# A change to a kernel

A Trainium2 kernel in Tile. Each change is traced through the code before it is run; then its result is given, and at the end why.

## The inputs

From the reference program:

~~~python
D_MODEL = 1024
BATCH = 1
SEQ = 1024
DEPTH = 1
CHUNK = 64
D_MIX = D_MODEL
N_GROUPS = 4
GW = D_MIX // N_GROUPS
HEAD_DIM = 64
N_HEADS_GROUP = GW // HEAD_DIM
ATTN_LEFT_CHUNKS = 8
N_BAND = ATTN_LEFT_CHUNKS + 1
REL_CLIP = 256
ATTN_SCALE = HEAD_DIM ** -0.5
NEG_INF = -1e30
RWKV_W_RANK = 32
RWKV_A_RANK = 32
RWKV_G_RANK = 64
RWKV_GN_EPS = HEAD_DIM * 1e-5
LRU_CONV = 4
LRU_C = 8.0
LRU_BLOCKS = N_HEADS_GROUP
LRU_BLOCK_DIM = GW // LRU_BLOCKS
ATTN_COLS = 3 * GW
HGRN_COLS = 4 * GW
RWKV_COLS = 3 * GW + RWKV_W_RANK + RWKV_A_RANK + RWKV_G_RANK
LRU_COLS = 2 * GW
D_IN = ATTN_COLS + HGRN_COLS + RWKV_COLS + LRU_COLS
MLP_HIDDEN = 4 * D_MODEL
RMS_EPS = 1e-6
kernel_name = 'hybrid_chunk_causal_block'
~~~

## The kernel

This version passes the check below. Parts that the changes do not touch are left out, as marked.

~~~python
import math
from contextlib import ExitStack
import concourse.bass as bass
import concourse.tile as tile
from concourse import mybir
from concourse._compat import with_exitstack
F32 = mybir.dt.float32
F32R = mybir.dt.float32r
BF16 = mybir.dt.bfloat16
I32 = mybir.dt.int32
AF = mybir.ActivationFunctionType
ALU = mybir.AluOpType
AX = mybir.AxisListType
MULT, ADD, SUB, MAX, MIN = ALU.mult, ALU.add, ALU.subtract, ALU.max, ALU.min
PSUM = bass.MemoryType.PSUM
DRAM = bass.MemoryType.DRAM
P = 128
D = 1024
SEQ = 1024
TH = 512
NK = 8
NHID = 32
NA, NB, NC, ND = 16, 11, 6, 3
NHI, NLO = 8, 9
PB = {"fm": 2, "pa": 2, "py": 1, "ph": 1}
CH = 64
RMS_EPS = 1e-6
GN_EPS = 64 * 1e-5
GELU_C = math.sqrt(2.0 / math.pi)
DECAY_C = math.exp(-0.5)
PRIO_UP = 200
NFILL = 4
NWR, NHL, NHO, NS1, NHL2, NHL3, NHO2, NR2, NXR, NJ = 4, 6, 2, 6, 12, 2, 6, 8, 4, 2
KORD = ((0, 1, 2, 3, 4, 5, 6, 7), (4, 5, 6, 7, 2, 3, 0, 1))
PO0 = (("fm", "fm", "pa", "pa"), ("fm", "fm", "pa", "pa"))
PO1 = (("fm", "fm", "pa", "pa"), ("py", "fm", "pa", "ph"))
NQ = NHID // 4
NTAIL = 2
ORDER = ("RALH", "RHAL")
PRIO = {"p1": 130, "R1": 200, "Rs00": 535, "Ah30": 730, "Rs11": 30, "Hq0": 400, "Ah11": 400, "At1": 400,
# ... lines 41 to 44 left out
LEVELS = (32, 16, 8, 4, 2, 1)
VEC = {}
# ... lines 47 to 51 left out
NVEC = _n
W_LO, W_K, W_R, W_V = 2560, 2048, 1792, 2304
H_Q, H_F, H_I, H_G = 768, 1024, 1280, 1536
A_Q, A_K, A_V = 0, 256, 512
L_X, L_G = 2688, 2944
def win_groups():
    fm = [W_LO, W_K, W_K + P, W_R, W_R + P, W_V, W_V + P, H_F, H_F + P, H_Q, H_Q + P]
    out = [(c, P) for c in fm]
    out += [(H_I, 256), (H_G, 256)]
    out += [(c, P) for c in (A_K, A_K + P, A_Q, A_Q + P)]
    out += [(A_V, 256)]
    out += [(c, P) for c in (L_X, L_X + P, L_G, L_G + P)]
    return out
@with_exitstack
def body(ctx: ExitStack, tc: tile.TileContext, A: dict, out: bass.AP, dbg=None, stop_after=None):
    nc = tc.nc
    V, S, G, T = nc.vector, nc.scalar, nc.gpsimd, nc.tensor
    const = ctx.enter_context(tc.tile_pool(name="const", bufs=1))
    dram = ctx.enter_context(tc.tile_pool(name="dram", bufs=1, space=DRAM))
    small = ctx.enter_context(tc.tile_pool(name="small", bufs=2))
    uid = [0]
    sec = ExitStack()
    def at(*key):
        sec.close()
        n = PRIO.get("".join(map(str, key)), 0)
        if n:
            sec.enter_context(tc.high_priority(offset=n))
    def nm(base):
        uid[0] += 1
        return f"{base}_{uid[0]}"
    def bank(name, tag="pa"):
        return psp.tile([P, 512], F32, tag=tag, name=nm(name), bufs=PB[tag])
    def bank2(name):
        return psp.tile([P, 2, 512], F32, tag="pb", name=nm(name), bufs=1)
    def load(name, shape, pool=const):
        t = pool.tile(shape, F32, tag=name, name=name)
        nc.sync.dma_start(t[:], A[name])
        return t
    vecs = const.tile([P, NVEC], F32, tag="vecs", name="vecs")
    ident = const.tile([P, P], F32, tag="ident", name="ident")
    ones = const.tile([P, P], F32, tag="ones", name="ones")
    G.memset(ones[:], 1.0)
    bcol = const.tile([P, 4], F32, tag="bcol", name="bcol")
    G.memset(bcol[:, 0:1], RMS_EPS)
    G.memset(bcol[:, 1:2], -math.log(2.0))
    G.memset(bcol[:, 2:3], 4.0 * RMS_EPS)
    G.memset(bcol[:, 3:4], GN_EPS)
    warm = const.tile([P, 1], F32, tag="warm", name="warm")
    S.activation(warm[:], bcol[:, 0:1], AF.Sqrt)
    B_EPS, B_LN, B_4EPS, B_GN = (bcol[:, i:i + 1] for i in range(4))
    def vec(name, i=0):
        c = VEC[name] + i
        return vecs[:, c:c + 1]
    consts = {}
    def load_consts():
        for name, shape in (("cmask", [P, 512]), ("masks", [P, 3 * CH]), ("bones", [P, 2]), ("rkw", [P, 4]),
                            ("lo2", [P, 256]), ("lnw", [P, 256]), ("lnb", [P, 256]), ("hnorm", [P, 256]),
                            ("lgate", [P, 512]), ("lam", [P, 2])):
            consts[name] = load(name, shape, keep)
        lm = ub("lm")[:, 0:6 * CH]
        nc.sync.dma_start(lm, A["lmask"])
        lm8 = keep.tile([P, 6 * CH], mybir.dt.uint8, tag="lm8", name="lm8")
        V.tensor_copy(lm8[:], lm)
        consts["lmask"] = lm8
        om = keep.tile([P, 25], F32, tag="om", name="om")
        V.tensor_scalar(om[:, 0:7], vecs[:, VEC["mu"]:VEC["mu"] + 7], -1.0, 1.0, MULT, ADD)
        V.tensor_scalar(om[:, 9:11], vecs[:, VEC["k_k"]:VEC["k_k"] + 2], -1.0, None, MULT)
        for i, name in ((13, "bx"), (15, "k_k"), (17, "k_a"), (21, "w0"), (23, "a0")):
            V.tensor_scalar(om[:, i:i + 2], vecs[:, VEC[name]:VEC[name] + 2], 0.5, None, MULT)
        V.tensor_scalar(om[:, 19:21], om[:, 17:19], -1.0, 1.0, MULT, ADD)
        consts["om"] = om
    def wraw(src):
        raw = wpool[0].tile([P, 1024], F32, tag="wr", name=nm("wr"), bufs=2)
        nc.sync.dma_start(raw[:], src)
        return raw
    def wload(src, eng=None):
        return wparts(wraw(src), eng)
    def wparts(raw, eng=None):
        wp = wpool[0]
        hi = wp.tile([P, 1024], F32R, tag="wh", name=nm("wh"))
        S.copy(hi[:], raw[:])
        lo = wp.tile([P, 1024], F32R, tag="wl", name=nm("wl"))
        V.tensor_tensor(lo[:], raw[:], hi[:].bitcast(F32), SUB)
        return hi, lo
    def split(eng_lo, hi, lo, src, scale=None):
        S.copy(hi, src)
        eng_lo.tensor_tensor(lo, src, hi.bitcast(F32), SUB)
    part1 = ctx.enter_context(ExitStack())
    wpool = [part1.enter_context(tc.tile_pool(name="wp", bufs=2))]
    psp_ = ctx.enter_context(ExitStack())
    psp = psp_.enter_context(tc.tile_pool(name="psp", bufs=1, space=PSUM))
    hp = part1.enter_context(tc.tile_pool(name="hp", bufs=8))
    ma = part1.enter_context(tc.tile_pool(name="ma", bufs=2))
    right = ctx.enter_context(ExitStack())
    keep = right.enter_context(tc.tile_pool(name="keep", bufs=1, side="right"))
    mx = right.enter_context(tc.tile_pool(name="mx", bufs=2, side="right"))
    def u(name, dt=F32):
        return ma.tile([P, 512], dt, tag="ua", name=nm(name), bufs=NA)
    def u3(name, w, dt=F32):
        return ma.tile([P, 512 // w, w], dt, tag="ua", name=nm(name), bufs=NA)
    def ub(name, dt=F32):
        return mx.tile([P, 512], dt, tag="ub", name=nm(name), bufs=NB)
    def uc(name, dt=F32):
        return mx.tile([P, 512], dt, tag="uc", name=nm(name), bufs=NC)
    def ud(name, dt=F32):
        return mx.tile([P, 512], dt, tag="ud", name=nm(name), bufs=ND)
    def ub3(name, w, dt=F32):
        return mx.tile([P, 512 // w, w], dt, tag="ub", name=nm(name), bufs=NB)
    def w4(name, shape):
        return mx.tile(shape, F32, tag="w4", name=nm(name), bufs=2)
    early = {}
    lastc = keep.tile([P, 7], F32, name="lastc")
    x3c = [keep.tile([P, 3], F32, name=f"x3c{j}") for j in range(2)]
    hlast = [keep.tile([P, 1], F32, name=f"hlast{j}") for j in range(2)]
    kk = [keep.tile([P, SEQ], F32, name=f"kk{j}") for j in range(2)]
    vv = keep.tile([P, NK, 256], F32, name="vv")
    sp8 = keep.tile([P, 4], F32, name="sp8")
    zqs = [keep.tile([P, 4, 2, CH], F32, name=f"zq{i}") for i in range(2)]
    rs_ = [keep.tile([P, 4], F32, name=f"rs{i}") for i in range(2)]
    rb_ = [keep.tile([P, TH], F32, name=f"rb{i}") for i in range(2)]
    Sbds = [keep.tile([P, 2, P], F32, name=f"Sbd{i}") for i in range(2)]
    hS = [keep.tile([P, CH], F32, name=f"hS{j}") for j in range(2)]
# ... lines 174 to 178 left out
    x1d = dram.tile([SEQ, D], F32, name="x1d")
    mixd = [dram.tile([NK, P, TH], F32, name=f"mixd{i}") for i in range(2)]
    def parts_in(hf, k, h):
        hi = hp.tile([P, TH], F32R, tag="hh", name=nm("hh"), bufs=NHI)
        S.mul(hi[:], h[:], vec("g_pre", k))
        lo = hp.tile([P, TH], F32R, tag="hl", name=nm("hl"), bufs=NLO)
        V.scalar_tensor_tensor(lo[:], h[:], vec("g_pre", k), hi[:].bitcast(F32), MULT, SUB)
        return hi, lo
    def xload(hf, k, tile):
        h = tile([P, TH], F32, name=nm("xT"))
        nc.sync.dma_start(h[:], A["xT"][:, k, hf * TH:(hf + 1) * TH])
        return h
    def inv_rms(pss, rs):
        S.activation(rs[:], pss, AF.Sqrt, bias=B_EPS, scale=1.0 / D)
        V.reciprocal(rs[:], rs[:])
    def spread(hf):
        rb = bank("rb")
        for t in range(4):
            dg = small.tile([P, P], F32, tag="pdg", name=nm("pdg"))
            V.tensor_scalar(dg[:], ident[:], rs_[hf][:, t:t + 1], None, MULT)
            T.matmul(rb[:, t * P:(t + 1) * P], ones[:], dg[:], start=True, stop=True)
        S.copy(rb_[hf][:], rb[:])
    def prep0():
        nc.sync.dma_start(vecs[:], A["vecs"])
        cols = W_LO, W_K
        hs, xs, ws = [], [], []
        for k in range(NK):
            xs.append(xload(0, k, lambda s, d, name: hp.tile(s, d, tag="hl", name=name, bufs=NLO)))
            if k < 2:
                ws.append(wraw(wsrc[cols[k]][0]))
        nc.sync.dma_start(ident[:], A["ident"])
        for k, h in enumerate(xs):
            hs.append(parts_in(0, k, h))
            if k < 2:
                early[cols[k]] = wparts(ws[k], (V, G)[k])
        stats(0)
        proj_pair(hs, *cols)
        spread(0)
        return hs
    def stats(hf):
        ss = small.tile([P, 4, 2], F32, tag="prs", name=nm("prs"))
        for t in range(4):
            for n in range(2):
                xt = ub("xsq")
                nc.sync.dma_start(xt[:], A["x"][hf * TH + t * P:hf * TH + (t + 1) * P, n * 512:(n + 1) * 512])
                S.activation(xt[:], xt[:], AF.Square, accum_out=ss[:, t, n:n + 1])
        V.tensor_tensor(rs_[hf][:], ss[:, :, 0], ss[:, :, 1], ADD)
        inv_rms(rs_[hf][:], rs_[hf])
    def prep1():
        hs = []
        for k in range(NK):
            h = xload(1, k, lambda s, d, name: hp.tile(s, d, tag="hl", name=name, bufs=NLO))
            hs.append(parts_in(1, k, h))
        return hs
    done = {}
    def proj_pair(hs, *cols):
        w = [early.pop(c) if c in early else wload(wsrc[c][0]) for c in cols]
        pss = [bank("fm", "fm") for _ in cols]
        for k in range(NK):
            for ps, (wh, wl) in zip(pss, w):
                mm_in(ps, wh, wl, hs, k)
        done.update(zip(cols, pss))
    def mm_in(ps, wh, wl, hs, k):
        hi, lo = hs[k]
        ks = slice(k * P, (k + 1) * P)
        T.matmul(ps[:], wh[:, ks], hi[:], start=(k == 0), stop=False, skip_group_check=True)
        T.matmul(ps[:], wl[:, ks], hi[:], start=False, stop=False, skip_group_check=True)
        T.matmul(ps[:], wh[:, ks], lo[:], start=False, stop=(k == NK - 1), skip_group_check=True)
    def proj_fm(hs, col):
        if col in done:
            return done.pop(col)
        wh, wl = wload(wsrc[col][0])
        ps = bank("fm", "fm")
        for k in range(NK):
            mm_in(ps, wh, wl, hs, k)
        return ps
    def proj_tm(hs, col):
        pss = [bank("tm", "fm") for _ in range(2)]
        for i, src in enumerate(wsrc[col]):
            wh, wl = wload(src)
            for t in range(4):
                tsl = slice(t * P, (t + 1) * P)
                o = pss[t // 2][:, 256 * (t % 2):256 * (t % 2) + 256]
                for kk in range(4):
# ... lines 263 to 265 left out
                    last = k == NK - 1
                    T.matmul(o, hi[:, tsl], wh[:, cs], start=(k == 0 and t % 2 == 0), stop=False, skip_group_check=True)
                    T.matmul(o, lo[:, tsl], wh[:, cs], start=False, stop=False, skip_group_check=True)
                    T.matmul(o, hi[:, tsl], wl[:, cs], start=False, stop=last, skip_group_check=True)
        return [pss[t // 2][:, 256 * (t % 2):256 * (t % 2) + 256] for t in range(4)]
    def c3(ap, t=CH):
        return ap.rearrange("p (c t) -> p c t", t=t)
    rw_state = {}
    def rwkv_shift(hf, ps, j, name):
        om = consts["om"]
        pc = u("pcs")
        V.tensor_tensor(pc[:], ps[:], rb_[hf][:], MULT)
        tmp = u("shtmp")
        S.activation(tmp[:], pc[:], AF.Identity, scale=om[:, j:j + 1])
        xs = u(name)
        V.scalar_tensor_tensor(xs[:, 1:TH], pc[:, 0:TH - 1], vec("mu", j), tmp[:, 1:TH], MULT, ADD)
        if hf == 0:
            V.tensor_copy(xs[:, 0:1], tmp[:, 0:1])
            V.tensor_copy(lastc[:, j:j + 1], pc[:, TH - 1:TH])
        else:
            V.scalar_tensor_tensor(xs[:, 0:1], lastc[:, j:j + 1], vec("mu", j), tmp[:, 0:1], MULT, ADD)
        return xs
    def rwkv(hf, hs):
# ... lines 289 to 297 left out
        al, be, kt, rt, vt = [], [], [], [], []
        pbon = bank("pbon")
        lam = small.tile([P, 2, 8], F32, tag="lam", name=nm("lam"))
        for j in range(2):
            at("Rs", j, hf)
            pw = bank("pw")
            T.matmul(pw[:], lo2[0:32, j * P:(j + 1) * P], lot[0:32, :], start=True, stop=True)
            sg = u("sg")
# ... lines 306 to 313 left out
            E = u("E")
# ... lines 315 to 333 left out
            n2 = small.tile([P, 8], F32, tag="n2", name=nm("n2"))
# ... lines 335 to 337 left out
            nb = u("nb")
            S.copy(nb[:].rearrange("p (n d) -> p n d", d=CH), n2[:].unsqueeze(2).to_broadcast([P, 8, CH]))
            for t in range(4):
                T.transpose(pnb[:, t * P:(t + 1) * P], nb[:, t * P:(t + 1) * P], ident[:])
# ... lines 342 to 356 left out
            v = rwkv_shift(hf, proj_fm(hs, W_V + j * P), 4 + j, "xv")
            pv = bank("pv")
            for t in range(4):
                T.transpose(pv[:, t * P:(t + 1) * P], v[:, t * P:(t + 1) * P], ident[:])
            vj = u3("vt", P)
            S.copy(vj[:], pv[:].rearrange("p (t f) -> p t f", f=P))
            vt.append(vj)
            al.append(al_)
            be.append(be_)
            kt.append(kt_)
            rt.append(rt_)
        bon = small.tile([P, 16], F32, tag="bon", name=nm("bon"))
        S.copy(bon[:], pbon[:, 0:16])
        QUADS = ((0, 0), (1, 1), (0, 1), (1, 0))
        def half(i):
            return slice(64 * i, 64 * i + 64)
        at("Rc", hf)
        Ld, Lo = u3("Ld", 32), u3("Lo", 32)
        plt = bank2("plt")
        for ti in range(4):
            for j in range(2):
                o = half(2 * ti + j)
                for p, cc in QUADS:
                    csl = half(2 * ti + cc)
                    T.matmul(plt[half(cc), p, o], be[j][half(p), csl], al[j][half(p), csl], start=True, stop=True)
        p4 = plt[:].rearrange("q p (n t) -> q p n t", t=CH)
        for b in range(4):
            r = slice(32 * b, 32 * b + 32)
            cc = 32 * (b % 2)
            S.copy(Ld[r].rearrange("q (p n) t -> q p n t", p=2), p4[r, :, :, cc:cc + 32])
        for c in range(2):
            r = slice(64 * c, 64 * c + 32)
            S.copy(Lo[r].rearrange("q (p n) t -> q p n t", p=2), p4[r, :, :, 32:64])
        at("Ri", hf)
        d1 = dram.tile([P, 16, 16], F32, tag="d1", name=nm("d1"), bufs=2)
        d2 = dram.tile([2, P, 16, 16], F32, tag="d2", name=nm("d2"), bufs=2)
# ... lines 393 to 404 left out
        XT = w4("XT", [P, 16, CH])
# ... lines 406 to 471 left out
        st = small.tile([P, 16, 6], F32, tag="st", name=nm("st"), bufs=1)
        mv = small.tile([P, 16, 2], F32, tag="mv", name=nm("mv"), bufs=1)
        for uu in range(2):
            for i in range(2):
# ... lines 476 to 499 left out
                Rs = mx.tile([P, 256], F32, tag="Rs", name=nm("Rs"), bufs=2)
                Us = mx.tile([P, 256], F32, tag="Us", name=nm("Us"), bufs=2)
# ... lines 502 to 509 left out
                for cc in range(2):
# ... lines 511 to 514 left out
                    if Sbd is not None:
# ... lines 516 to 520 left out
                        SL = mx.tile([P, 2, P], F32, tag="SL", name=nm("SL"), bufs=1)
# ... lines 522 to 560 left out
        rstd = small.tile([P, 16], F32, tag="grs", name=nm("grs"), bufs=1)
# ... lines 562 to 587 left out
    def to_mix(y, hf, f0, tile2k, ptag):
        for j in range(2):
            pm = bank("pm", ptag)
            for t in range(4):
                T.transpose(pm[:, t * P:(t + 1) * P], y[t // 2][:, t % 2, j * P:(j + 1) * P], ident[:])
            m = tile2k("mx")
            S.copy(m[:], pm[:])
            nc.sync.dma_start(mixd[hf][f0 + j], m[:])
    def hgrn(hf, hs):
        lmask = consts["lmask"][:]
        at("Hf", hf)
        fq, fs = [], []
        kp = mx.tile([P, 2, 512], F32, tag="kp", name=nm("kp"), bufs=1)
        for j in range(2):
            pf = proj_fm(hs, H_F + j * P)
            f = ub("f")
            V.tensor_tensor(f[:], pf[:], rb_[hf][:], MULT)
            S.activation(kp[:, j, :], f[:], AF.Abs)
            S.activation(kp[:, j, :], kp[:, j, :], AF.Exp, scale=-1.0)
            fs.append(f)
        S.activation(kp[:], kp[:], AF.Ln, bias=1.0)
        for j in range(2):
            f, key = fs[j], kp[:, j, :]
            lf = ub("lf")
            V.scalar_tensor_tensor(lf[:], f[:], 0.0, key, MIN, SUB)
            V.tensor_tensor(key, lf[:], f[:], SUB)
            S.activation(key, key, AF.Exp, bias=B_LN)
            cum = f
            V.tensor_tensor_scan(cum[:], consts["cmask"][:], lf[:], 0.0, MULT, ADD)
            fq.append((key, cum))
        at("Hq", hf)
        for j in range(2):
            pq = proj_fm(hs, H_Q + j * P)
            q = ub("q")
            V.tensor_tensor(q[:], pq[:], rb_[hf][:], MULT)
            q2 = ub("q2")
            S.activation(q2[:], q[:], AF.Tanh, scale=0.5)
            V.scalar_tensor_tensor(q2[:], q2[:], 1.0, q[:], ADD, MULT)
            fq[j] = (*fq[j], q2)
        at("Hv", hf)
        iv = [ub3("iv", P) for _ in range(2)]
        gg = [ub3("gg", P) for _ in range(2)]
        pi = proj_tm(hs, H_I)
        for t in range(4):
            for j in range(2):
                S.mul(iv[j][:, t, :], pi[t][:, j * P:(j + 1) * P], rs_[hf][:, t:t + 1])
        pg = proj_tm(hs, H_G)
        for t in range(4):
            th = ub("th")
            g = th[:, 256:512]
            S.mul(g, pg[t], rs_[hf][:, t:t + 1])
            S.activation(th[:, 0:256], g, AF.Tanh, scale=0.5)
            for j in range(2):
                js = slice(j * P, (j + 1) * P)
                V.scalar_tensor_tensor(gg[j][:, t, :], th[:, js], 1.0, g[:, js], ADD, MULT)
        for j in range(2):
            key, cum, q2 = fq[j]
            at("Hz", j, hf)
            G.tensor_tensor(gg[j][:], gg[j][:],
                            consts["hnorm"][:, j * P:(j + 1) * P].unsqueeze(1).to_broadcast([P, 4, P]), MULT)
            att = [ub3("att", P) for _ in range(2)]
            for p in range(2):
                G.memset(att[p][:], 0.0)
            for li, h in enumerate(LEVELS):
                v4 = lambda t: t.rearrange("p (b two h) -> p b two h", two=2, h=h)
                z = ub("z")
                z4 = v4(z[:])
                if h > 1:
                    c4 = v4(cum[:])
                    ref = c4[:, :, 0, h - 1:h].to_broadcast([P, TH // (2 * h), h])
                    G.tensor_tensor(z4[:, :, 1, :], c4[:, :, 1, :], ref, SUB)
                    G.tensor_tensor(z4[:, :, 0, :], ref, c4[:, :, 0, :], SUB)
                    S.activation(z[:], z[:], AF.Exp)
                    V.tensor_tensor(z4[:, :, 0, :], z4[:, :, 0, :], v4(key)[:, :, 0, :], MULT)
                else:
                    G.tensor_tensor(z4[:, :, 1, :], v4(cum[:])[:, :, 1, :], v4(cum[:])[:, :, 0, :], SUB)
                    S.activation(z4[:, :, 1, :], z4[:, :, 1, :], AF.Exp)
                    G.tensor_copy(z4[:, :, 0, :], v4(key)[:, :, 0, :])
                zq = zqs[li % 2]
                for p in range(2):
                    r = slice(64 * p, 64 * p + 64)
                    up = lambda t: t[r].rearrange("p (t b two h) -> p t b two h", t=4, two=2, h=h)[:, :, :, 1, :]
                    V.tensor_tensor(zq[r, :, p, :].rearrange("p t (b h) -> p t b h", h=h), up(z), up(q2), MULT)
                pz = bank("pz", "ph")
                for t in range(4):
                    T.matmul(pz[:, t * P:(t + 1) * P], z[:, t * P:(t + 1) * P], zq[:, t, :, :].rearrange("p a b -> p (a b)"), start=True, stop=True)
                for p in range(2):
                    V.copy_predicated(att[p][:].rearrange("p t (b two h) -> p t b two h", two=2, h=h)[:, :, :, 1, :],
                                      lmask[:, li * CH:(li + 1) * CH].rearrange("p (b h) -> p b h", h=h).unsqueeze(1)
                                      .to_broadcast([P, 4, CH // h, h]),
                                      pz[:].rearrange("p (t c b h) -> p t c b h", t=4, c=2, h=h)[:, :, p])
            dq = ub("dq")
            G.tensor_tensor(dq[:], q2[:], key, MULT)
            pdt = bank("pdt", "ph")
            for t in range(4):
                T.matmul(pdt[:, 2 * t:2 * t + 2], dq[:, t * P:(t + 1) * P], consts["bones"][:], start=True, stop=True)
            dots = small.tile([P, 4, 2], F32, tag="dots", name=nm("dots"))
            S.copy(dots[:], pdt[:, 0:8].rearrange("p (t h) -> p t h", h=2))
            at("Hs", j, hf)
            qe = ub("qe")
            S.activation(qe[:], cum[:], AF.Exp)
            lamz = small.tile([P, 8], F32, tag="lamz", name=nm("lamz"))
            qe3, c38 = c3(qe[:]), c3(cum[:])
            S.copy(lamz[:], qe3[:, :, CH - 1])
            V.tensor_tensor(qe[:], qe[:], q2[:], MULT)
            ke = ub("ke")
            G.tensor_tensor(c3(ke[:]), c38[:, :, CH - 1:CH].to_broadcast([P, 8, CH]), c38, SUB)
            S.activation(ke[:], ke[:], AF.Exp)
            V.tensor_tensor(ke[:], ke[:], key, MULT)
            pke = bank("pke", "ph")
            for t in range(4):
                T.transpose(pke[:, t * P:(t + 1) * P], ke[:, t * P:(t + 1) * P], ident[:])
            ket = ub3("ket", P)
            S.copy(ket[:], pke[:].rearrange("p (t f) -> p t f", f=P))
            sall = ub3("sall", CH)
            for cc in range(2):
                pin = bank("pin", "ph")
                r = slice(64 * cc, 64 * cc + 64)
                for t in range(4):
                    for p in range(2):
                        ps_ = slice(64 * p, 64 * p + 64)
                        T.matmul(pin[ps_, t * CH:(t + 1) * CH], ket[r, t, ps_], iv[j][r, t, ps_], start=True, stop=True)
                S.copy(sall[:, cc::2, :], pin[:, 0:256].rearrange("p (t v) -> p t v", v=CH))
            for c in range(8):
                if c or hf:
                    prev = hS[j][:] if c == 0 else sall[:, c - 1, :]
                    V.scalar_tensor_tensor(sall[:, c, :], prev, lamz[:, c:c + 1], sall[:, c, :], MULT, ADD)
            o = ub3("o", P)
            for p in range(2):
                po = bank("po", "ph")
                r = slice(64 * p, 64 * p + 64)
                for t in range(4):
                    T.matmul(po[:, t * CH:(t + 1) * CH], att[p][:, t, :], iv[j][:, t, r], start=(t == 0), stop=False,
                             skip_group_check=True)
                for c in range(8):
                    st_ = hS[j][r, :] if c == 0 else sall[r, c - 1, :]
                    if c == 0 and hf == 0:
                        continue
                    t, cc = c // 2, c % 2
                    T.matmul(po[64 * cc:64 * cc + 64, t * CH:(t + 1) * CH], qe[r, c * CH:(c + 1) * CH], st_,
                             start=False, stop=True, skip_group_check=True)
                G.tensor_tensor(o[:, :, r], iv[j][:, :, r], dots[:, :, p:p + 1].to_broadcast([P, 4, CH]), MULT)
                V.tensor_tensor(o[:, :, r], po[:, 0:256].rearrange("p (t v) -> p t v", v=CH), o[:, :, r], ADD)
            G.tensor_copy(hS[j][:], sall[:, 7, :])
            sq = ub("osq")
            S.activation(sq[:].rearrange("p (t f) -> p t f", f=P), o[:], AF.Square)
            ms = small.tile([P, 8], F32, tag="hms", name=nm("hms"))
            V.tensor_reduce(ms[:], sq[:].rearrange("p (n v) -> p n v", v=CH), AX.X, ADD)
            S.activation(ms[:], ms[:], AF.Sqrt, bias=B_4EPS, scale=4.0 / CH)
            V.reciprocal(ms[:], ms[:])
            o3 = o[:].rearrange("p t (h v) -> p (t h) v", v=CH)
            V.tensor_tensor(o3, o3, ms[:].unsqueeze(2).to_broadcast([P, 8, CH]), MULT)
            V.tensor_tensor(o[:], o[:], gg[j][:], MULT)
            if dbg:
                dbg(f"yb{hf}{j}", o)
            pm = bank("pm", "ph")
            for t in range(4):
                T.transpose(pm[:, t * P:(t + 1) * P], o[:, t, :], ident[:])
            m = ub("mx")
            S.copy(m[:], pm[:])
            nc.sync.dma_start(mixd[hf][2 + j], m[:])
    def attention(hf, hs):
# ... lines 750 to 752 left out
        for j in range(2):
# ... lines 754 to 757 left out
            V.scalar_tensor_tensor(q[:], pq[:], 0.125, rb_[hf][:], MULT, MULT)
            qs.append(q)
        pv = proj_tm(hs, A_V)
        for t in range(4):
            S.mul(vv[:, 4 * hf + t, :], pv[t], rs_[hf][:, t:t + 1])
        for j in range(2):
            bias = mx.tile([P, 2, 640], F32, tag="bias", name=nm("bias"), bufs=1)
            for t in range(4):
# ... lines 766 to 774 left out
                scs = [mx.tile([P, 640], F32, tag="sc", name=nm("sc"), bufs=2) for _ in range(2)]
                stat2 = small.tile([P, 2, 4], F32, tag="stat", name=nm("stat"), bufs=2)
# ... lines 777 to 792 left out
                for p in range(2):
# ... lines 794 to 796 left out
                    pt = mx.tile([P, 5, P], F32, tag="pt", name=nm("pt"), bufs=2)
# ... lines 798 to 805 left out
                rn = mx.tile([P, P], F32, tag="rn", name=nm("rn"), bufs=3)
# ... lines 807 to 819 left out
    def lru_setup():
        lam = consts["lam"][:]
        w = [keep.tile([P, 2], F32, name=f"lw{i}") for i in range(4)]
# ... lines 823 to 837 left out
    def lru(hf, hs):
# ... lines 839 to 841 left out
        cvp = mx.tile([P, 2, TH], F32, tag="cvp", name=nm("cvp"), bufs=1)
# ... lines 843 to 900 left out
    def out_load(hf, land=None):
        mhl = {}
        for k in KORD[hf]:
            m = land[k] if land else hp.tile([P, TH], F32, tag="hl", name=nm("mraw"), bufs=NLO)
            nc.sync.dma_start(m[:], mixd[hf][k])
            hi = hp.tile([P, TH], F32R, tag="hh", name=nm("mh"), bufs=NHI)
            lo = hp.tile([P, TH], F32R, tag="hl", name=nm("ml"), bufs=NLO)
            split(V, hi[:], lo[:], m[:])
            mhl[k] = (hi, lo)
        return mhl
    def out_mm(hf, mhl):
# ... lines 912 to 915 left out
        ss = small.tile([P, 4, 2], F32, tag="oss", name=nm("oss"))
# ... lines 917 to 937 left out
    def residual(hf, ys, ss):
        rs = small.tile([P, 4], F32, tag="ors", name=nm("ors"))
        V.tensor_tensor(rs[:], ss[:, :, 0], ss[:, :, 1], ADD)
        inv_rms(rs[:], rs)
        s2 = small.tile([P, 4, 2], F32, tag="oss", name=nm("oss"))
# ... lines 943 to 957 left out
        r2 = small.tile([P, 4], F32, tag="mrs", name=nm("mrs"))
# ... lines 959 to 967 left out
    def part2():
        right.close()
        pw1 = ctx.enter_context(tc.tile_pool(name="pw1", bufs=1, side="right", reuse_waits="tile"))
        ctx2 = ctx.enter_context(ExitStack())
        pb0 = ctx2.enter_context(tc.tile_pool(name="pb0", bufs=1, side="right", reuse_waits="tile"))
        raw0_ = ctx2.enter_context(ExitStack())
        praw0 = raw0_.enter_context(tc.tile_pool(name="praw0", bufs=1, side="right", reuse_waits="tile"))
        raw0 = [praw0.tile([P, TH], F32, name=f"raw0{k}") for k in range(NK)]
        B1 = [(pb0.tile([P, TH], F32R, name=f"b1h{k}"), pb0.tile([P, TH], F32R, name=f"b1l{k}")) for k in range(NK)]
        def raw(name):
            return pw1.tile([P, 1024], F32, tag="wr", name=nm(name), bufs=NWR)
        nhl = [0]
        hl2 = []
        def hl(name):
            nhl[0] += 1
            if hl2 and nhl[0] % (NHL + hl2[-1][1]) >= NHL:
                t = hl2[-1][0].tile([P, 2, 512], F32R, tag="hl2", name=nm(name), bufs=hl2[-1][1])
            else:
                t = pw1.tile([P, 2, 512], F32R, tag="hl", name=nm(name), bufs=NHL)
            return t
        def parts(src, name, eng):
            t = hl(name)
            S.copy(t[:, 0, :], src)
            eng.tensor_tensor(t[:, 1, :], src, t[:, 0, :].bitcast(F32), SUB)
            return t[:, 0, :], t[:, 1, :]
        hx = [[dram.tile([P, 2, 512], F32, name=f"hx{i}_{q}") for q in range(NQ)] for i in range(7)]
        tx = [[dram.tile([P, 2, 512], F32, name=f"tx{i}_{q}") for q in range(NQ)] for i in range(3)]
        def mm1(ps, w, b, start, stop):
            wh, wl = w
            for k in range(4):
                ks = slice(k * P, (k + 1) * P)
                bh, bl = b[k]
                T.matmul(ps[:], wh[:, ks], bh[:], start=(start and k == 0), stop=False, skip_group_check=True)
                T.matmul(ps[:], wh[:, ks], bl[:], start=False, stop=False, skip_group_check=True)
                T.matmul(ps[:], wl[:, ks], bh[:], start=False, stop=(stop and k == 3), skip_group_check=True)
        def relu2(dst, src):
            S.activation(dst, src, AF.Relu)
            S.activation(dst, dst, AF.Square)
        def ho(name):
            return pw1.tile([P, 512], F32, tag="ho", name=nm(name), bufs=NHO)
        def ho2(name):
            return psc.tile([P, 512], F32, tag="ho2", name=nm(name), bufs=NHO2)
        def put(p, i, h):
            nc.sync.dma_start(hx[i][p // 2][:, p % 2, :], h[:])
        def w2_sums(p):
            b = psc.tile([P, 3, 512], F32, tag="w2s", name=nm("w2s"), bufs=1)
            ps_ = slice(512 * (p % 2), 512 * (p % 2) + 512)
            b11, b12, b22 = (b[:, i, :] for i in range(3))
            for i, c in enumerate((0, 1, 3)):
                nc.sync.dma_start(b[:, i, :], A["w2"][c, p // 2][:, ps_])
            V.tensor_tensor(b22, b22, b12, SUB)
            V.tensor_tensor(b12, b12, b11, SUB)
            V.tensor_tensor(b11, b22, b11, ADD)
            for i, t in enumerate((b12, b11, b22)):
                nc.sync.dma_start(tx[i][p // 2][:, p % 2, :], t)
        def w1load(c):
            r = raw("w1")
            nc.sync.dma_start(r[:], A["w1"][c])
            return r
        def up_first(p):
            r0 = w1load(2 * p)
            w = [parts(r0[:, i * 512:(i + 1) * 512], "w11", V) for i in range(2)]
            a = bankm("pa_")
            mm1(a, w[0], B1[0:4], True, True)
            s1 = pw1.tile([P, 512], F32, tag="s1", name=nm("s1"), bufs=NS1)
            S.copy(s1[:], a[:])
            return r0, a, s1, w[1]
        def up_c11(p, a, w):
            mm1(a, w, B1[4:8], False, True)
            h = ho("ho")
            relu2(h[:], a[:])
            put(p, 0, h)
            return h
        def up_rest(p, r0, a, s1, w12):
# ... lines 1042 to 1050 left out
            s5 = psc.tile([P, 512], F32, tag="s5", name=nm("s5"), bufs=2)
# ... lines 1052 to 1056 left out
            s6 = psc.tile([P, 512], F32, tag="s6", name=nm("s6"), bufs=2)
# ... lines 1058 to 1100 left out
        def h2t(ys, k, newbank):
            ps = newbank("h2")
            for t in range(4):
                T.transpose(ps[:, t * P:(t + 1) * P], ys[t, k // 4][:, (k % 4) * P:(k % 4 + 1) * P], ident[:])
            return ps
# ... lines 1106 to 1119 left out
        ps2 = ctx.enter_context(tc.tile_pool(name="ps2", bufs=1, space=PSUM, reuse_waits="tile"))
        def bankm(name):
            return ps2.tile([P, 512], F32, tag="m", name=nm(name), bufs=8)
        fst = []
        def fill(n):
            for p in range(0, n, 2):
                q = range(p, min(p + 2, n))
                for p in q:
                    fst.append(up_first(p))
                for p in q:
                    up_c11(p, fst[p][1], fst[p][3])
# ... lines 1131 to 1134 left out
        pb1 = pb1_.enter_context(tc.tile_pool(name="pb1", bufs=1, reuse_waits="tile"))
        Bt = [[(pb1.tile([P, TH], F32R, name=f"bt{i}h{k}"), pb1.tile([P, TH], F32R, name=f"bt{i}l{k}"))
# ... lines 1137 to 1139 left out
        praw1 = raw1_.enter_context(tc.tile_pool(name="praw1", bufs=1, reuse_waits="tile"))
        raw1 = [praw1.tile([P, TH], F32, name=f"raw1{k}") for k in range(NK)]
        def bsplit(i, k, src, eng):
            split(eng, Bt[i][k][0][:], Bt[i][k][1][:], src)
# ... lines 1144 to 1172 left out
        psc = pb1_.enter_context(tc.tile_pool(name="psc", bufs=1, reuse_waits="tile"))
# ... lines 1174 to 1185 left out
        p2r, p2h, p2a = (ctx.enter_context(tc.tile_pool(name=f"p2{x}", bufs=1, reuse_waits="tile"))
                         for x in "rha")
        hl2.append((p2h, NHL2))
        gml = p2a.tile([P, D], F32, name="gml")
        c11, c12, c21, c22 = ([p2a.tile([P, 512], F32, name=f"c{n}{t}") for t in range(4)] for n in (11, 12, 21, 22))
        nraw = [0]
        def raw2(name):
            nraw[0] += 1
            if nraw[0] % (NWR + NR2) < NWR:
                return raw(name)
            return p2r.tile([P, 1024], F32, tag="wr2", name=nm(name), bufs=NR2)
        def load(src, name):
            r = raw2(name)
            nc.sync.dma_start(r[:], src)
            return r
        def split2(r, name):
            h, l = hl(name), hl(name)
            h_, l_ = (z[:].rearrange("p a b -> p (a b)") for z in (h, l))
            S.copy(h_, r[:])
            V.tensor_tensor(l_, r[:], h_.bitcast(F32), SUB)
            return h, l
        W2 = lambda c: (lambda q: load(A["w2"][c, q], "wb"))
        TX = lambda i: (lambda q: load(tx[i][q][:].rearrange("p a b -> p (a b)"), "wt"))
        def t4(q):
            r, r2 = W2(2)(q), TX(1)(q)
            V.tensor_tensor(r[:], r[:], r2[:], SUB)
            return r
        def mm2(banks, x, y, t, i, start, stop):
            (ah, al), (bh, bl) = x, y
            tsl = slice(t * P, (t + 1) * P)
            o = banks[t][:]
            T.matmul(o, ah[:, i, tsl], bh[:, i, :], start=start, stop=False, skip_group_check=True)
            T.matmul(o, ah[:, i, tsl], bl[:, i, :], start=False, stop=False, skip_group_check=True)
            T.matmul(o, al[:, i, tsl], bh[:, i, :], start=False, stop=stop, skip_group_check=True)
# ... lines 1220 to 1235 left out
        def whole(*a):
            for _ in product(*a):
                pass
        def four():
            return [bankm("q") for _ in range(4)]
        ss = small.tile([P, 8, 4], F32, tag="fss", name="fss", bufs=1)
        def square(src, r, j):
            junk = p2a.tile([P, 512], F32, tag="junk", name=nm("junk"), bufs=NJ)
            S.activation(junk[:], src, AF.Square, accum_out=ss[:, r, j:j + 1])
        def xres(r):
            xt = p2a.tile([P, 1024], F32, tag="xr", name=nm("x1r"), bufs=NXR)
            nc.sync.dma_start(xt[:], x1d[r * P:(r + 1) * P, :])
            return xt
        def finish(r, c, j, rs, xt):
            js = slice(j * 512, (j + 1) * 512)
            V.scalar_tensor_tensor(c[:], c[:], rs, xt[:, js], MULT, ADD)
            nc.sync.dma_start(out[r * P:(r + 1) * P, js], c[:])
# ... lines 1253 to 1300 left out
        for t in product(3, t4, a, True, NTAIL):
# ... lines 1302 to 1304 left out
            V.tensor_tensor(c21[t][:], c21[t][:], g0, MULT)
            S.activation(ss[:, r, 3:4], ss[:, r, 0:1], AF.Sqrt, bias=ss[:, r, 2:3], scale=1.0 / D)
            V.reciprocal(ss[:, r, 3:4], ss[:, r, 3:4])
            finish(r, c21[t], 0, ss[:, r, 3:4], xts[t])
            finish(r, c22[t], 1, ss[:, r, 3:4], xts[t])
        at()
    def early_by(n):
        return tc.high_priority(offset=n) if n else ExitStack()
    for hf in range(2):
        if hf == 0:
            with early_by(PRIO.get("p0", 0)):
                hs = prep0()
            load_consts()
            for z in zqs + Sbds:
                G.memset(z[:], 0.0)
        else:
            with early_by(PRIO.get("p1", 0)):
                hs = prep1()
        for f in ORDER[hf]:
            with early_by(PRIO.get(f + str(hf), 0)):
                {"R": rwkv, "A": attention, "L": lru, "H": hgrn}[f](hf, hs)
                at()
            if f == "R" and hf == 0:
                at("st")
                lru_setup()
# ... lines 1330 to 1335 left out
def pack(inputs):
    import numpy as np
    f = {k: np.asarray(v) for k, v in inputs.items()}
    a = {}
    x = f["x"][0]
    a["x"] = x
    a["xT"] = x.T.reshape(NK, P, SEQ).transpose(1, 0, 2)
    w_in = f["w_in"][0]
    tiles = []
    for c, w in win_groups():
        per = 1024 // w
        blk = w_in[:, c:c + w].reshape(NK // per, per, P, w).transpose(0, 2, 1, 3).reshape(NK // per, P, 1024)
        tiles.append(blk)
    a["win"] = np.concatenate(tiles, 0)
    fm = lambda v: v.reshape(-1, P).T
    mu = f["rwkv_mu"][0]
    cw = f["lru_conv_w"][0]
    cols = [fm(f["norm_mix_pre"][0]), fm(f["norm_mlp_pre"][0]), fm(mu), fm(f["rwkv_w0"][0]), fm(f["rwkv_a0"][0]),
            fm(f["rwkv_k_k"][0]), fm(f["rwkv_k_a"][0]), fm(cw.reshape(-1)), fm(f["lru_conv_b"][0]),
            fm(f["lru_ba"][0]), fm(f["lru_bx"][0])]
    a["vecs"] = np.concatenate(cols, 1)
    assert a["vecs"].shape == (P, NVEC)
    a["lam"] = fm(f["lru_lambda"][0])
    a["ident"] = np.eye(P, dtype=np.float32)
    t = np.arange(TH)
    a["cmask"] = np.broadcast_to((t % CH != 0).astype(np.float32), (P, TH))
    s_, t_ = np.meshgrid(np.arange(P), np.arange(P), indexing="ij")
    t64 = np.arange(CH)[None, :]
    ms = [s_[:, :CH] % CH < t64, s_[:, :CH] % CH <= t64, s_[:, :CH] % CH <= t64]
    a["masks"] = np.concatenate(ms, 1).astype(np.float32)
    lm = []
    for h in LEVELS:
        m = (s_ // (2 * h) == t_ // (2 * h)) & (s_ % (2 * h) < h)
        lm.append(m.reshape(P, P // (2 * h), 2, h)[:, :, 1, :].reshape(P, CH))
    a["lmask"] = np.concatenate(lm, 1).astype(np.float32)
    half = np.zeros((P, 2), np.float32)
    half[:CH, 0] = 1
    half[CH:, 1] = 1
    a["bones"] = half
    rk = f["rwkv_r_k"][0].reshape(2, P)
    rkw = np.zeros((P, 4), np.float32)
    for j in range(2):
        rkw[:CH, 2 * j] = rk[j, :CH]
        rkw[CH:, 2 * j + 1] = rk[j, CH:]
    a["rkw"] = rkw
    a["lo2"] = np.concatenate([f["rwkv_w2"][0], f["rwkv_a2"][0], f["rwkv_g2"][0]], 0)
    bc = lambda v: np.broadcast_to(v, (P, v.shape[-1]))
    a["lnw"], a["lnb"], a["hnorm"] = bc(f["rwkv_ln_w"][0]), bc(f["rwkv_ln_b"][0]), bc(f["hgrn_norm"][0])
    g = np.zeros((P, 4, P), np.float32)
    for i, nme in enumerate(("lru_wa", "lru_wx")):
        w = f[nme][0]
        for j in range(2):
            g[:CH, 2 * i + j, :CH] = w[2 * j]
            g[CH:, 2 * i + j, CH:] = w[2 * j + 1]
    a["lgate"] = g.reshape(P, 512)
    rel = np.clip(np.arange(640)[None, :] - 512 - np.arange(P)[:, None], -256, 256) + 256
    ab = f["attn_rel_bias"][0][:, rel]
    ab[:, :CH, 576:] = -1e30
    ab[:, CH:, :CH] = -1e30
    a["abias"] = ab
    a["wout"] = f["w_out"][0].reshape(4, 2, P, 2, 512).transpose(3, 0, 2, 1, 4).reshape(2, 4, P, 1024)
    a["w1"] = f["mlp_w1"][0].reshape(NK, P, NHID, P).transpose(2, 1, 0, 3).reshape(NHID, P, 1024)
    a["w2"] = f["mlp_w2"][0].reshape(NQ, 2, 2, P, 2, 512).transpose(2, 4, 0, 3, 1, 5).reshape(4, NQ, P, 1024)
    a["gpost"], a["gmlp"] = bc(f["norm_mix_post"][0]), bc(f["norm_mlp_post"][0])
    return {k: np.ascontiguousarray(v) for k, v in a.items()}
def kernel(**inputs):
    import concourse.bacc as bacc
    from concourse.bass_utils import run_bass_kernel_spmd
    a = pack(inputs)
    nc = bacc.Bacc("TRN2", target_bir_lowering=False, num_devices=1)
    aps = {k: nc.dram_tensor(f"in_{k}_dram", v.shape, mybir.dt.from_np(v.dtype), kind="ExternalInput").ap()
           for k, v in a.items()}
    o = nc.dram_tensor("out_0_dram", (SEQ, D), F32, kind="ExternalOutput").ap()
    with tile.TileContext(nc) as tc:
        body(tc, aps, o)
    r = run_bass_kernel_spmd(nc, [{f"in_{k}_dram": v for k, v in a.items()}], core_ids=[0])
    return r.results[0]["out_0_dram"].reshape(1, SEQ, D)
~~~

## The check

Each version is built for the chip and then run in the instruction-level simulator with its race detector on. The run must end, and the outputs must be finite and agree with the reference within bounds. A version can fail by a data race, a semaphore race, a deadlock, NaN or inf, wrong values, a read of memory that it has not written, or a refusal by the build. The simulator fills memory that was never written with NaN and refuses most reads of bytes that still belong to an earlier tile. Tile gives a tile its slot at its first write; tiles of one tag take their slots in the order in which the code first writes them, while other ready work may be reordered; a deadlock over slots is found when the kernel is built. The race detector takes semaphore waits and drains, with what follows from them, as order. Queue order serves between TensorE's matmuls and transposes, except in the row-tile case below; on another engine it does not order a compute instruction's write after an earlier compute instruction's read, whatever the distance. It also counts as data races, when nothing orders them, two engines on one PSUM bank and 32-partition quadrant, reads included; two matmuls from different row tiles of one tiling mode into one bank and quadrant; and two Pool instructions in which different Q7 cores both read or both write the same 16 partitions, the cores being counted from each operand's start partition. A wait on an engine's compute instruction covers its earlier compute instructions. Most reads of SBUF or PSUM bytes last written under another tensor's name are refused, padding included.

## Change 1, to the kernel above

~~~diff
--- before.py
+++ after.py
@@ -20,7 +20,7 @@
 TH = 512
 NK = 8
 NHID = 32
-NA, NB, NC, ND = 16, 11, 6, 3
+NA, NB, NC, ND = 16, 12, 6, 3
 NHI, NLO = 8, 9
 PB = {"fm": 2, "pa": 2, "py": 1, "ph": 1}
 CH = 64
@@ -108,9 +108,9 @@
                             ("lo2", [P, 256]), ("lnw", [P, 256]), ("lnb", [P, 256]), ("hnorm", [P, 256]),
                             ("lgate", [P, 512]), ("lam", [P, 2])):
             consts[name] = load(name, shape, keep)
-        lm = ub("lm")[:, 0:6 * CH]
+        lm = ub("lm")[:, 0:6 * 32]
         nc.sync.dma_start(lm, A["lmask"])
-        lm8 = keep.tile([P, 6 * CH], mybir.dt.uint8, tag="lm8", name="lm8")
+        lm8 = keep.tile([P, 6 * 32], mybir.dt.uint8, tag="lm8", name="lm8")
         V.tensor_copy(lm8[:], lm)
         consts["lmask"] = lm8
         om = keep.tile([P, 25], F32, tag="om", name="om")
@@ -166,7 +166,7 @@
     kk = [keep.tile([P, SEQ], F32, name=f"kk{j}") for j in range(2)]
     vv = keep.tile([P, NK, 256], F32, name="vv")
     sp8 = keep.tile([P, 4], F32, name="sp8")
-    zqs = [keep.tile([P, 4, 2, CH], F32, name=f"zq{i}") for i in range(2)]
+    zqs = [keep.tile([P, 256], F32, name=f"zq{i}") for i in range(2)]
     rs_ = [keep.tile([P, 4], F32, name=f"rs{i}") for i in range(2)]
     rb_ = [keep.tile([P, TH], F32, name=f"rb{i}") for i in range(2)]
     Sbds = [keep.tile([P, 2, P], F32, name=f"Sbd{i}") for i in range(2)]
@@ -271,6 +271,9 @@
     def c3(ap, t=CH):
         return ap.rearrange("p (c t) -> p c t", t=t)
     rw_state = {}
+    QUADS = ((0, 0), (1, 1), (0, 1), (1, 0))
+    def half(i):
+        return slice(64 * i, 64 * i + 64)
     def rwkv_shift(hf, ps, j, name):
         om = consts["om"]
         pc = u("pcs")
@@ -367,9 +370,6 @@
             rt.append(rt_)
         bon = small.tile([P, 16], F32, tag="bon", name=nm("bon"))
         S.copy(bon[:], pbon[:, 0:16])
-        QUADS = ((0, 0), (1, 1), (0, 1), (1, 0))
-        def half(i):
-            return slice(64 * i, 64 * i + 64)
         at("Rc", hf)
         Ld, Lo = u3("Ld", 32), u3("Lo", 32)
         plt = bank2("plt")
@@ -611,10 +611,12 @@
             lf = ub("lf")
             V.scalar_tensor_tensor(lf[:], f[:], 0.0, key, MIN, SUB)
             V.tensor_tensor(key, lf[:], f[:], SUB)
-            S.activation(key, key, AF.Exp, bias=B_LN)
             cum = f
             V.tensor_tensor_scan(cum[:], consts["cmask"][:], lf[:], 0.0, MULT, ADD)
-            fq.append((key, cum))
+            ck = lf
+            V.scalar_tensor_tensor(ck[:], cum[:], math.log(2.0), key, ADD, SUB)
+            S.activation(key, key, AF.Exp, bias=B_LN)
+            fq.append((key, cum, ck))
         at("Hq", hf)
         for j in range(2):
             pq = proj_fm(hs, H_Q + j * P)
@@ -641,13 +643,12 @@
                 js = slice(j * P, (j + 1) * P)
                 V.scalar_tensor_tensor(gg[j][:, t, :], th[:, js], 1.0, g[:, js], ADD, MULT)
         for j in range(2):
-            key, cum, q2 = fq[j]
+            key, cum, ck, q2 = fq[j]
             at("Hz", j, hf)
             G.tensor_tensor(gg[j][:], gg[j][:],
                             consts["hnorm"][:, j * P:(j + 1) * P].unsqueeze(1).to_broadcast([P, 4, P]), MULT)
-            att = [ub3("att", P) for _ in range(2)]
-            for p in range(2):
-                G.memset(att[p][:], 0.0)
+            att = ub3("att", CH)
+            G.memset(att[:], 0.0)
             for li, h in enumerate(LEVELS):
                 v4 = lambda t: t.rearrange("p (b two h) -> p b two h", two=2, h=h)
                 z = ub("z")
@@ -656,26 +657,25 @@
                     c4 = v4(cum[:])
                     ref = c4[:, :, 0, h - 1:h].to_broadcast([P, TH // (2 * h), h])
                     G.tensor_tensor(z4[:, :, 1, :], c4[:, :, 1, :], ref, SUB)
-                    G.tensor_tensor(z4[:, :, 0, :], ref, c4[:, :, 0, :], SUB)
+                    G.tensor_tensor(z4[:, :, 0, :], ref, v4(ck[:])[:, :, 0, :], SUB)
                     S.activation(z[:], z[:], AF.Exp)
-                    V.tensor_tensor(z4[:, :, 0, :], z4[:, :, 0, :], v4(key)[:, :, 0, :], MULT)
                 else:
                     G.tensor_tensor(z4[:, :, 1, :], v4(cum[:])[:, :, 1, :], v4(cum[:])[:, :, 0, :], SUB)
                     S.activation(z4[:, :, 1, :], z4[:, :, 1, :], AF.Exp)
                     G.tensor_copy(z4[:, :, 0, :], v4(key)[:, :, 0, :])
                 zq = zqs[li % 2]
+                V.tensor_tensor(zq[:].rearrange("p (b h) -> p b h", h=h), z4[:, :, 1, :], v4(q2[:])[:, :, 1, :], MULT)
+                pz = bank2("pz")
+                for t in range(4):
+                    for p, cc in QUADS:
+                        c = 2 * t + cc
+                        T.matmul(pz[half(cc), p, 32 * t:32 * t + 32], z[half(p), half(c)], zq[half(p), 32 * c:32 * c + 32],
+                                 start=True, stop=True)
                 for p in range(2):
-                    r = slice(64 * p, 64 * p + 64)
-                    up = lambda t: t[r].rearrange("p (t b two h) -> p t b two h", t=4, two=2, h=h)[:, :, :, 1, :]
-                    V.tensor_tensor(zq[r, :, p, :].rearrange("p t (b h) -> p t b h", h=h), up(z), up(q2), MULT)
-                pz = bank("pz", "ph")
-                for t in range(4):
-                    T.matmul(pz[:, t * P:(t + 1) * P], z[:, t * P:(t + 1) * P], zq[:, t, :, :].rearrange("p a b -> p (a b)"), start=True, stop=True)
-                for p in range(2):
-                    V.copy_predicated(att[p][:].rearrange("p t (b two h) -> p t b two h", two=2, h=h)[:, :, :, 1, :],
-                                      lmask[:, li * CH:(li + 1) * CH].rearrange("p (b h) -> p b h", h=h).unsqueeze(1)
-                                      .to_broadcast([P, 4, CH // h, h]),
-                                      pz[:].rearrange("p (t c b h) -> p t c b h", t=4, c=2, h=h)[:, :, p])
+                    V.copy_predicated(att[:, 4 * p:4 * p + 4, :].rearrange("p t (b two h) -> p t b two h", two=2, h=h)[:, :, :, 1, :],
+                                      lmask[:, li * 32:(li + 1) * 32].rearrange("p (b h) -> p b h", h=h).unsqueeze(1)
+                                      .to_broadcast([P, 4, 32 // h, h]),
+                                      pz[:, p, 0:128].rearrange("p (t b h) -> p t b h", t=4, h=h))
             dq = ub("dq")
             G.tensor_tensor(dq[:], q2[:], key, MULT)
             pdt = bank("pdt", "ph")
@@ -700,34 +700,34 @@
             ket = ub3("ket", P)
             S.copy(ket[:], pke[:].rearrange("p (t f) -> p t f", f=P))
             sall = ub3("sall", CH)
-            for cc in range(2):
-                pin = bank("pin", "ph")
-                r = slice(64 * cc, 64 * cc + 64)
-                for t in range(4):
-                    for p in range(2):
-                        ps_ = slice(64 * p, 64 * p + 64)
-                        T.matmul(pin[ps_, t * CH:(t + 1) * CH], ket[r, t, ps_], iv[j][r, t, ps_], start=True, stop=True)
-                S.copy(sall[:, cc::2, :], pin[:, 0:256].rearrange("p (t v) -> p t v", v=CH))
+            pin = bank2("pin")
+            for t in range(4):
+                for p, cc in QUADS:
+                    T.matmul(pin[half(p), cc, half(t)], ket[half(cc), t, half(p)], iv[j][half(cc), t, half(p)],
+                             start=True, stop=True)
+            S.copy(sall[:].rearrange("p (t c) v -> p c t v", c=2), pin[:, :, 0:256].rearrange("p c (t v) -> p c t v", v=CH))
             for c in range(8):
                 if c or hf:
                     prev = hS[j][:] if c == 0 else sall[:, c - 1, :]
                     V.scalar_tensor_tensor(sall[:, c, :], prev, lamz[:, c:c + 1], sall[:, c, :], MULT, ADD)
             o = ub3("o", P)
-            for p in range(2):
-                po = bank("po", "ph")
-                r = slice(64 * p, 64 * p + 64)
-                for t in range(4):
-                    T.matmul(po[:, t * CH:(t + 1) * CH], att[p][:, t, :], iv[j][:, t, r], start=(t == 0), stop=False,
-                             skip_group_check=True)
-                for c in range(8):
-                    st_ = hS[j][r, :] if c == 0 else sall[r, c - 1, :]
-                    if c == 0 and hf == 0:
-                        continue
-                    t, cc = c // 2, c % 2
-                    T.matmul(po[64 * cc:64 * cc + 64, t * CH:(t + 1) * CH], qe[r, c * CH:(c + 1) * CH], st_,
-                             start=False, stop=True, skip_group_check=True)
-                G.tensor_tensor(o[:, :, r], iv[j][:, :, r], dots[:, :, p:p + 1].to_broadcast([P, 4, CH]), MULT)
-                V.tensor_tensor(o[:, :, r], po[:, 0:256].rearrange("p (t v) -> p t v", v=CH), o[:, :, r], ADD)
+            G.tensor_tensor(o[:].rearrange("p t (h v) -> p (t h) v", v=CH), iv[j][:].rearrange("p t (h v) -> p (t h) v", v=CH),
+                            dots[:].rearrange("p t h -> p (t h)").unsqueeze(2).to_broadcast([P, 8, CH]), MULT)
+            o4 = o[:].rearrange("p t (h v) -> p h t v", v=CH)
+            po = bank("po", "ph")
+            for t in range(4):
+                for p in range(2):
+                    for cc in range(2):
+                        T.matmul(po[half(cc), half(4 * p + t)], att[half(cc), 4 * p + t, :], iv[j][half(cc), t, half(p)],
+                                 start=True, stop=True)
+            V.tensor_tensor(o4, po[:].rearrange("p (h t v) -> p h t v", h=2, v=CH), o4, ADD)
+            ps_ = bank2("ps")
+            for t in range(4):
+                for p, cc in QUADS:
+                    c = 2 * t + cc
+                    st_ = hS[j][half(p), :] if c == 0 else sall[half(p), c - 1, :]
+                    T.matmul(ps_[half(cc), p, half(t)], qe[half(p), half(c)], st_, start=True, stop=True)
+            V.tensor_tensor(o4, ps_[:, :, 0:256].rearrange("p h (t v) -> p h t v", v=CH), o4, ADD)
             G.tensor_copy(hS[j][:], sall[:, 7, :])
             sq = ub("osq")
             S.activation(sq[:].rearrange("p (t f) -> p t f", f=P), o[:], AF.Square)
@@ -1315,7 +1315,7 @@
             with early_by(PRIO.get("p0", 0)):
                 hs = prep0()
             load_consts()
-            for z in zqs + Sbds:
+            for z in Sbds + hS:
                 G.memset(z[:], 0.0)
         else:
             with early_by(PRIO.get("p1", 0)):
@@ -1359,14 +1359,14 @@
     a["ident"] = np.eye(P, dtype=np.float32)
     t = np.arange(TH)
     a["cmask"] = np.broadcast_to((t % CH != 0).astype(np.float32), (P, TH))
-    s_, t_ = np.meshgrid(np.arange(P), np.arange(P), indexing="ij")
+    s_, t_ = np.meshgrid(np.arange(P), np.arange(CH), indexing="ij")
     t64 = np.arange(CH)[None, :]
     ms = [s_[:, :CH] % CH < t64, s_[:, :CH] % CH <= t64, s_[:, :CH] % CH <= t64]
     a["masks"] = np.concatenate(ms, 1).astype(np.float32)
     lm = []
     for h in LEVELS:
-        m = (s_ // (2 * h) == t_ // (2 * h)) & (s_ % (2 * h) < h)
-        lm.append(m.reshape(P, P // (2 * h), 2, h)[:, :, 1, :].reshape(P, CH))
+        m = (s_ % CH // (2 * h) == t_ // (2 * h)) & (s_ % (2 * h) < h)
+        lm.append(m.reshape(P, CH // (2 * h), 2, h)[:, :, 1, :].reshape(P, 32))
     a["lmask"] = np.concatenate(lm, 1).astype(np.float32)
     half = np.zeros((P, 2), np.float32)
     half[:CH, 0] = 1
~~~

### Trace

1. Hunks in order.
- NB 11 → 12: tag "ub" in pool mx gains one slot of [P,512] F32, 2048 bytes per partition.
- load_consts: lm view and lm8 shrink from 384 to 192 columns.
- zqs: [P,4,2,64] F32 (2048 bytes) becomes [P,256] (1024 bytes), two of them, so 2048 bytes are freed.
- QUADS and half move from rwkv up to body scope.
- hgrn: ck overwrites lf and is carried through fq; the Exp of key moves after the scan.
- att: two ub tiles become one, [P,8,64].
- Level loop: z's lower half takes ref - ck; zq becomes compact; pz moves from tag "ph" to bank2 (tag "pb", two banks); matmuls become 64-row; copy_predicated uses the 32-wide mask.
- pin: one bank2. po: split into po ("ph") and ps_ (bank2).
- Init loop: zeroes Sbds + hS, no longer zqs.
- pack: lmask becomes [P,192].

2. Space. The "ub" slot adds 2048 bytes. zqs frees 2 × 1024 = 2048, and lm8 goes from 384 to 192 bytes. Net growth is not positive, both on the right side (keep and mx). PSUM: "pb" already exists with bufs=1 through plt; "ph" stays. The bank count is fm 2 + pa 2 + py 1 + ph 1 + pb 2 = 8, unchanged.

3. Name scope. Does anything shadow half or QUADS inside body? pack has its own local `half`, in another function. In hgrn, `ps_` is now a tile; body's `psp_` is a different name. The old `ps_ = slice(...)` was local and its uses are removed. `r` was used in the removed loops; in the kept hgrn lines after them (`sq`, `ms`, `pm`) no r appears. `p` and `cc` are set in loops. rwkv calls half after the definition in body. Does a hidden line in rwkv assign half? Unlikely to matter, and not printed.

4. Mask DMA: `lm = ub("lm")[:, 0:192]` receives A["lmask"], 6 arrays of [128,32] = [128,192]. In pack: t_ covers 0..63, s_ has shape (128,64). `ms` uses s_[:, :64], same values. m for h=32: s%64//32... precedence: `s_ % CH // (2*h)` is (s%64)//(64)=0 and t//64=0, and s%64<32. reshape (P,1,2,32)[:,:,1,:] gives (P,1,32) → (P,32). For h=1: (s%64)//2 == t//2, s even; reshape (P,32,2,1) picks odd t. Correct: row s at chunk half, query column t upper. Is s_ used after as 128 columns? `rel` uses np.arange; no printed use of s_ afterwards.

5. ck algebra. key before Exp holds lf - f, where lf = min(f,0) - ln(1+e^-|f|) = logsigmoid(f); lf - f = logsigmoid(-f). key = exp(that - ln 2) = 0.5·(1-sigmoid). ck = (cum + ln2) - key_log. ref - ck = ref - cum + key_log - ln2; exp gives exp(ref-cum)·key. That equals the old product. Order: ck is written from cum after the scan, reads key before Exp overwrites it, all on named tiles Tile tracks. cum = f: the scan writes f in place; V.tensor_tensor(key, lf, f) reads f beforehand. ck = lf is written after the scan read lf. Input cum and key, both full 128 partitions; legal.
Overflow? ref - cum for lower half: ref is the cum at h-1, the end of the lower half, so ref - cum ≤ 0; fine. For very negative key_log the exp tends to 0.

6. scalar_tensor_tensor `(cum + ln2) - key`: in0=cum, scalar, in1=key. Precision: cum may reach hundreds in magnitude, error 1e-5 level. The old path already formed ref - cum with similar rounding. Accepted.

7. fq bookkeeping: fq.append((key, cum, ck)), then `fq[j] = (*fq[j], q2)` gives (key, cum, ck, q2); the unpack matches. G.tensor_copy for h=1 uses v4(key), key already exponentiated: z lower = key, as ref - cum = 0 at h=1. Right.

8. ub slots, NB=12, in write order; a tile is released after its last reader. Live through the j loop: f0 (cum0), lf0 (ck0), f1, lf1, q2_0, q2_1, iv×2, gg×2: 10. Then "att" makes 11, z makes 12. Does that fit? Old: lf died after the scan, so cum×2, q2×2, iv×2, gg×2 = 8, att×2 = 10, z = 11 = NB. New is 12 = NB. Same slack of one z. Before: during Hv, th tiles: 10 live with 2 for th. Fine. After levels: ck0 dead (last read at h=2), z dead. For j=0: 9 + att = 10 live; dq takes the 11th, qe, ke, ket, sall, o. Live list at Hs, j=0: cum0, f1, lf1, q2_0, q2_1, iv×2, gg×2, att = 10. dq freed after the dots matmul. qe: 11. ke: 12; its last reads of cum0, q2_0 (qe multiply) come by then. After qe·q2, q2_0 is dead; after ke's subtract, cum0 is dead. Live: f1, lf1, q2_1, iv×2, gg×2, att, qe, ke = 10. ket 11, ke dies after transposes → 10. sall 11; ket dies after pin → 10. o: 11. osq after att, qe, sall die; mx too. Never beyond 12.

9. j=1 start: live f1, lf1, q2_1, iv1, gg1 (iv0, gg0 dead) plus att, z: easy. Do slots in the old passing flow match in other users? Hf: f, lf ×2 =4; q: q, q2 each: 4 + q2_0 + q + q2_1 ≤ 7. xsq, lm and hidden uses elsewhere only see more slots. prep-phase "ub" use in other mixers interleaves through the in-order first writes; hgrn tiles released as above by themselves. Does interleaving with another mixer change that? Tiles of one tag are granted in code order, so later mixers' tiles wait behind. A hidden mixer's tile earlier in code finishes on its own unless it needs "pb" held by hgrn.

10. "pb" order: plt (rwkv) then pz..., ORDER[0]="RALH", ORDER[1]="RHAL". With bufs=1, tiles are granted in code order: rwkv hf0's bank2 uses, possibly hidden ones, then hgrn hf0's, then rwkv hf1's. Cross-tag waits: hgrn(0) "ub" tiles come before rwkv(1)'s. All resources in code order means the earliest unfinished instruction can always proceed; a cycle needs code order itself to be infeasible. Within hgrn one bank2 is live at a time: pz released after copy_predicated, pin after S.copy, ps_ after V add. Clean.

11. Uninitialised reads. zq: written whole, [P,256] via (b h): for h=32, z4[:, :, 1, :] is [P,8,32], b=8; 8·32=256. For h=1, b=256. Good, so no memset is needed. The column map: chunk c's upper entries lie at 32c..32c+31; z4 enumerates b in time order, 32/h blocks per chunk. Matmul rhs `zq[half(p), 32*c:32*c+32]` fits. hS memset: G.memset over [P,64]; hS read when hf=0, c=0 by the ps_ matmul: zeros give 0. hS is later rewritten by G.tensor_copy after the ps_ matmuls; tracked.

12. pz matmuls: lhsT z[half(p), half(c)] is K=64, M=64; rhs N=32; out pz[half(cc), p, 32t..] partitions 64cc. Row tile is p, column tile cc; bank is p. So each bank takes only one row tile: bank p ↔ row p. No different-row-tile conflict. The QUADS order is that of plt. start=True for each: first_mm clears bits over the bank × written quadrants, not data, and nothing accumulates, so earlier columns stay. Correct numerically: pz[s, p, t*32+u] = Σ_d key-side z[d,s]·zq[d,u].

13. copy_predicated: att[:, 4p:4p+4] with columns (b two h) upper, 4×(32/h)×h; mask [P, 4, 32/h, h]; data pz[:, p, 0:128] split likewise. lmask rows: partition s of either half uses s%64. The att layout is index 4p+t, rows half(cc) are chunk 2t+cc's keys, columns its 64 queries. Matches po's lhsT att[half(cc), 4p+t, :]. The broadcast mask after unsqueeze(1) is [P,1,b,h] → [P,4,b,h]; as before.

14. pin: out pin[half(p), cc, half(t)], operands at partitions half(cc): row tile cc, bank cc. half(t) = 64t..64t+63 for t=0..3, under 256. One row tile per bank. Evacuation: sall "p (t c) v -> p c t v" with chunk 2t+c from pin[:, c, t]; [P,2,4,64] both; correct, ScalarE with 3 free dims, the same rank as p4's copies.

15. po: out po[half(cc), half(4p+t)], one bank "ph". Operands are on half(cc): row tile cc, and the output is also on half(cc): quadrants 0-1 for cc=0, 2-3 for cc=1. Two row tiles write one bank, but in different quadrants. The check's race concerns one bank and quadrant, so disjoint quadrants are clear; the Trainium skill's PSUM page likewise reports the collision for two row tiles per bank × quadrant. Its quoted guide is blunter ("different row tiles are not able to access the same PSUM bank at the same time"), yet the check counts by quadrant.

16. Does the old pin have the mirrored case? There, both p columns shared row cc and a bank; nothing further rests on that.

17. ps_: out ps_[half(cc), p, half(t)], operands qe[half(p), half(c)], state on half(p): row p, bank p. Fine. half(c), c up to 7: 448..511. sall[half(p), c-1, :] K=64, N=64. Partitions align for lhsT and rhs. Is sall scanned before use? V's c loop writes sall in place; Tile orders the matmul after it.

18. V adds: o4 = o "p t (h v) -> p h t v", [P,2,4,64], po "p (h t v)": index (4p+t)·64+v. Correct. ps_[:, :, 0:256] → [P,2,4,64]. Only one PSUM input each. The G op on o: [P,8,64] with dots "(t h)" order, o's "(t h)" order: consistent. Two DVE adds in place with o4 as in1 and out; same pattern.

19. Pool neighbours. All G ops in hgrn span 128 partitions, so cores match partitions. The dropped G.memset(zq) waits mattered only for zq. h=1 keeps z lower by G and upper by S.

20. Remaining reader: `S.activation(z[:], Exp)` on upper cum-ref ≤ 0. Old V multiply's removal drops only its own wait. pdt still uses "ph", followed by pke, po, pm, sequentially. PSUM quadrant reads: V reads of bank2's p half against T writes of the other bank; Tile serialises same-bank pairs of two engines within a tensor.

21. Weighing. No fault emerged. The riskiest new access is po's shared bank with two row tiles, closed by `po[half(cc), half(4 * p + t)]`, which puts the row tiles in disjoint quadrants. Next is the ub pressure of 12 live, closed by NB = 12. Forecast: the version is expected to pass, with residual doubt over unseen priority interleaving and bank2 users in rwkv.

Verdict before the run: it passes the check (chance of passing: 83 in 100).

### Result

The version passed the check. It also gave the right result on a Trainium2 chip.

## Why change 1 passed

A near version deadlocked:

~~~text
DeadlockException: Deadlock detected!
Tile z_401_2748 (needed by I-2749, InstTensorTensor from kernel.py::659) is waiting for a slot of tag 'ub' of pool 'mx' (bufs=11); all of that tag's slots are held by att_400_2746, f_356_2369, f_361_2404, gg_378_2495, gg_379_2496, iv_376_2493, iv_377_2494, lf_362_2409, lf_363_2415, q2_369_2454, q2_375_2490.
Tile mh_900_6478 (needed by I-6480, InstTensorCopy from kernel.py::137) is waiting for a slot of tag 'hh' of pool 'hp' (bufs=8); all of that tag's slots are held by hh_461_3253, hh_464_3259, hh_467_3265, hh_470_3271, hh_473_3277, hh_476_3283, hh_479_3289, hh_482_3295.
[cut]
~~~

From that version to this one:

~~~diff
--- before.py
+++ after.py
@@ -21,5 +21,5 @@
 NK = 8
 NHID = 32
-NA, NB, NC, ND = 16, 11, 6, 3
+NA, NB, NC, ND = 16, 12, 6, 3
 NHI, NLO = 8, 9
 PB = {"fm": 2, "pa": 2, "py": 1, "ph": 1}
~~~

The tightest place is tag "ub" of pool mx at the first level of hgrn's `Hz` loop. The change keeps each `lf` alive as `ck = lf`, because `ref` minus `v4(ck[:])` reads it in every level with `h > 1`. When j=0 reaches `z = ub("z")`, the held tiles are two f (as cum), two lf (as ck), two q2, two iv, two gg and one att: 11. The first z is the twelfth, and `NA, NB, NC, ND = 16, 12, 6, 3` gives it a slot.

The near version differs only in `NB` = 11. Its message lists exactly those 11 holders, att_400, f_356, f_361, gg_378, gg_379, iv_376, iv_377, lf_362, lf_363, q2_369 and q2_375, with z_401 waiting. None can be freed first: this j's levels need z, and the j=1 tiles are read only later. The waiting mh_900 on tag 'hh' is likely a consequence: the eight holders, numbered after z_401, are the second half's parts from prep1, which that half's mixers, coming after this hgrn, still need, and out_load's tiles stand behind them.

The kernel before the change had two att tiles but let lf die after the scan, so 10 were held and z was the eleventh of 11. The rule, that a tile needs a free slot of its tag at its first write, comes from the check and is shown by the message.

The trace in hindsight. The forecast was right. Step 8 decided it: 10 tiles plus att plus z make 12, equal to `NB`; the near version's message confirms the 11 holders. Step 10's claim that code order excludes a cycle presupposes that each tag's own count fits, which step 8 supplies for "ub". Steps 3, 9 and 10 touch left-out lines of rwkv and other mixers, step 3 with "Unlikely to matter"; the pass settles for the build that slots and names there hold. The doubt in step 15 about po, two row tiles in one bank but in disjoint quadrants, is settled by the simulator pass for the checker, and the chip run gave the right result.

To carry over. When a change keeps a scratch tile alive into a later loop (here `ck = lf`), recount the live tiles of its tag at that loop's first new write and compare with `bufs`; removing another tile of the tag may not pay for it.
